# Transformer block with attention mixer and product-key routed expert sums

A Trainium2 kernel in raw Bass, and a series of changes to it. Each change is traced through the code, then its result is given.

The kernel runs a mixer, attention, a residual step, product-key routing and an expert stage over nine tiles of 128 tokens. Each stage is a block of up to five engine queues that are ordered against each other by counting semaphores. In `experts` the loop covers `GT` = 256 steps, two dense groups of 128 weight blocks each: the sync queue loads `uw`, `vw` and `gw` into two-deep slots, the scalar and vector engines split `uw` and `vw` into high and low float32r parts, and the tensor engine runs `hidden` and `down` into PSUM. Beside this, gpsimd issues 384 gathers of expert rows into a six-slot `ring`, and the vector engine dots them, waits for a scalar Gelu and adds them to `accS` in pairs. The steps named in `NSTEP` interleave layer normalisation and output stores with that loop.

## The inputs

The reference program's inputs, by name, type and shape:

~~~text
x_prompt: float32 [1, 128, 1024]
x_sample: float32 [1, 1024, 1024]
cache_ckv: float32 [1, 1, 128, 256]
cache_krope: float32 [1, 1, 128, 64]
c: float32 [1, 1024]
c_ctx: float32 [1024]
w_mod: float32 [1, 1024, 6144]
b_mod: float32 [1, 6144]
w_in: float32 [1, 1024, 1728]
w_s: float32 [1, 4, 128, 128]
b_s: float32 [1, 4, 128]
g_q: float32 [1, 384]
w_qb: float32 [1, 384, 768]
g_kv: float32 [1, 256]
w_kvb: float32 [1, 256, 1024]
w_o: float32 [1, 1024, 1024]
ln1_g: float32 [1, 1024]
ln1_b: float32 [1, 1024]
w_pq: float32 [1, 1024, 2048]
sub_keys: float32 [1, 8, 2, 128, 128]
u_tab: float32 [1, 16384, 1024]
v_tab: float32 [1, 16384, 1024]
ln2_g: float32 [1, 1024]
ln2_b: float32 [1, 1024]
~~~

## The kernel

This version passes the check below. Parts that the changes do not touch are left out, as marked.

~~~python
import math
from contextlib import ExitStack
import numpy as np
import concourse.bass as bass
from concourse import mybir
F32 = mybir.dt.float32
F32R = mybir.dt.float32r
BF16 = mybir.dt.bfloat16
U32 = mybir.dt.uint32
ALU = mybir.AluOpType
ACT = mybir.ActivationFunctionType
AX = mybir.AxisListType
P = 128
D = 1024
DK = D // P
SEQ, DEC, PAST = 128, 1024, 128
T = SEQ + DEC
NT = T // P
G, GD = 4, 128
AW = G * GD
H, NOPE, ROPE, VD = 4, 128, 64, 128
QR, KVR = 384, 256
QK, KK = QR // P, KVR // P
IN_COLS = 2 * AW + QR + KVR + ROPE
Z = ((0, AW), (AW, AW), (2 * AW, QR), (2 * AW + QR, KVR + ROPE))
KT = NT + 1
NKS = (KT - 1) * P
CW = 384
SCALE = 1.0 / math.sqrt(NOPE + ROPE)
PH, NKEY, TOPK = 8, 128, 16
HS = 2 * PH
PAIRS = PH * TOPK
NE = NKEY * NKEY
ALPHA = 2.0 ** 0.25
EPS = 1e-6
GRID_W = 64
LOW = -3.0e38
CT = CW // P
TB = 32
CB = CW // TB
UB = 4
U = 8
STILES = (0, 1, 2)
DENSE = ((3, 4, 5), (6, 7, 8))
NS = len(STILES)
NDB = len(DENSE) * CB
# ... lines 47 to 56 left out
    def __init__(self, eng, sem):
        self.eng, self.sem, self.n = eng, sem, 0
# ... lines 59 to 62 left out
def build(nc, a):
    es = ExitStack()
    used = set()
    def sb(stack, name, shape, dt=F32):
        return stack.enter_context(nc.sbuf_tensor(name, shape, dt))
    def sem(name):
        assert name not in used
        used.add(name)
        return es.enter_context(nc.semaphore(name))
    with es:
        x1_dram = nc.dram_tensor("x1_scratch", [T, D], F32, kind="Internal").ap()
        g_dram = nc.dram_tensor("g_scratch", [NDB, P, NKEY, TB], F32, kind="Internal").ap()
        gate_dram = nc.dram_tensor("gate_scratch", [2, P, D], F32, kind="Internal").ap()
        PS = [es.enter_context(nc.psum_tensor(f"bank{b}", [P, 512], F32)) for b in range(8)]
# ... lines 77 to 99 left out
def mixer_inputs(nc, a, sb, sem, PS, ident, modc, sp1, silu, bmod, aoT, boT, qT, qrT, krT, kT, vv):
    with ExitStack() as c:
# ... lines 102 to 135 left out
        NJ, NW = 2 * DK, 4
# ... lines 137 to 155 left out
            def _(sp):
                sp.dma_start(cond[:, :, :], a["cond"]).then_inc(cl, 16)
                sp.dma_start(bmod[:, :], a["b_mod"]).then_inc(cl, 16)
                sp.dma_start(xt[:, :, :], a["xT"][0, :, :, :]).then_inc(xl, 16)
                sp.dma_start(rot[:, :, :], a["rot"][0, :, :, :]).then_inc(rl, 16)
                with sp.Fori(0, NJ // NW) as j:
                    for k in range(NW):
                        sp.wait_ge(m_used, j * NW + k + 1)
                        sp.dma_start(wm[:, k, :, :], a["w_mod"][j * NW + k, :, :, :]).then_inc(ml[k], 16)
                with sp.Fori(1, NT) as i:
                    sp.wait_ge(h_ready, i)
                    sp.dma_start(xt[:, :, :], a["xT"][i, :, :, :]).then_inc(xl, 16)
                    sp.wait_ge(qr_ready, i)
                    sp.dma_start(rot[:, :, :], a["rot"][i, :, :, :]).then_inc(rl, 16)
            @block.gpsimd
            def _(pool):
                pool.memset(ident[:, :], 0.0).then_inc(id0, 1)
                pool.wait_ge(id0, 1)
                pool.affine_select(out=ident[:, :], in_=ident[:, :], compare_op=ALU.not_equal, fill=1.0,
                                   base=0, pattern=[[-1, P]], channel_multiplier=1).then_inc(id1, 1)
                pool.wait_ge(id1, 1)
# ... lines 177 to 241 left out
            def _(dve):
                dve.wait_ge(cl, 32)
                dve.wait_ge(m_used, NJ + NW)
                bc = bmod[:, 0:NJ].rearrange("p (j o) -> p j o", o=1).to_broadcast([P, NJ, 2])
                dve.tensor_tensor(modc[:, 0:NJ, :], PS[7][:, 0:2 * NJ].rearrange("p (j c) -> p j c", c=2), bc,
                                  ALU.add).then_inc(m_made, 1)
                dve.wait_ge(m_made, 1)
                dve.tensor_scalar(sp1[:, 0, :, :], modc[:, DK:2 * DK, :], 1.0, None, ALU.add).then_inc(mod_ready, 1)
                dve.wait_ge(wl, nw * 16)
                dve_tile(dve, 0, 0)
                with dve.Fori(1, NT) as i:
                    dve_tile(dve, i, 1)
# ... lines 254 to 385 left out
            def _(pe):
                pe.sem_inc(m_used, NW)
                pe.wait_ge(silu_ready, 1)
                pe.wait_ge(id1, 1)
                acc = PS[7][:, 0:2 * NJ].rearrange("p (j c) -> p j c", c=2)
                with pe.Fori(0, NJ // NW) as j:
                    for w in range(NW):
                        pe.wait_ge(ml[w], (j + 1) * 16)
                        for k in range(DK):
                            mm = pe.matmul(acc[:, j * NW + w, :], wm[:, w, k, :], silu[:, k, :],
                                           start=(k == 0), stop=(k == DK - 1))
                        mm.then_inc(m_used, 1)
                pe.wait_ge(wl, nw * 16)
                pe.wait_ge(mod_ready, 1)
                keys(pe, cckT)
                values(pe, cckT)
                project(pe, 0, 0)
                project(pe, 1, 1)
                finish(pe, 0)
                with pe.Fori(0, (NT - 3) // 2) as j:
                    project(pe, j * 2 + 2, 0)
                    finish(pe, j * 2 + 1)
                    project(pe, j * 2 + 3, 1)
                    finish(pe, j * 2 + 2)
                project(pe, NT - 1, 0)
                finish(pe, NT - 2)
                finish(pe, NT - 1)
def attention(nc, a, sb, sem, PS, ident, modc, sp1, silu, bmod, boT, qT, qrT, krT, kT, vv):
    with ExitStack() as c:
# ... lines 415 to 431 left out
        with nc.Block() as block:
            @block.sync
            def _(sp):
                for k in range(2):
                    sp.dma_start(wm[:, k, :, :], a["w_mod"][J0 + k, :, :, :]).then_inc(ml[k], 16)
                with sp.Fori(1, 2 * DK) as j:
                    for k in range(2):
                        sp.wait_ge(m_used, j * 2 + k - 1)
                        sp.dma_start(wm[:, k, :, :], a["w_mod"][j * 2 + (J0 + k), :, :, :]).then_inc(ml[k], 16)
            def inc(nkeys):
                return 3 if nkeys < NKS else 1
# ... lines 443 to 496 left out
            def _(pe):
                pe_tile(pe, 0, P, 0, False)
                with pe.Fori(1, NT) as i:
                    pe_tile(pe, i, NKS, P, True)
# ... lines 501 to 532 left out
            def _(dve):
                dve_tile(dve, 0, P)
                with dve.Fori(1, NT) as i:
                    dve_tile(dve, i, NKS)
                dve.wait_ge(m_used, 4 * DK)
                bc = bmod[:, J0:].rearrange("p (j o) -> p j o", o=1).to_broadcast([P, 4 * DK, 2])
                dve.tensor_tensor(modc[:, J0:, :], PS[7][:, 0:8 * DK].rearrange("p (j c) -> p j c", c=2), bc,
                                  ALU.add).then_inc(m_made, 1)
                dve.wait_ge(m_made, 1)
                dve.tensor_scalar(sp1[:, 1, :, :], modc[:, 4 * DK:5 * DK, :], 1.0, None,
                                  ALU.add).then_inc(mod_ready, 1)
                dve.wait_ge(mod_ready, 1)
            def act_tile(act, i, nkeys):
                nb_ = (nkeys + CW - 1) // CW
                for h in range(H):
# ... lines 548 to 553 left out
                    if nkeys == NKS:
                        act.wait_ge(t_ready, n * 3 + 2)
                        act.wait_ge(t_ev, n * 3 + 1)
                        act.activation(prT[:, t, CW:2 * CW], PS[4][:, 0:CW], ACT.Copy).then_inc(t_ev, 1)
                    act.wait_ge(o_ev, n + 1)
                    act.activation(boT[:, h, bass.ds(i * P, P)], PS[6][:, 0:P], ACT.Copy).then_inc(bo_ev, 1)
            @block.scalar
            def _(act):
                act_tile(act, 0, P)
                with act.Fori(1, NT) as i:
                    act_tile(act, i, NKS)
def residual_one(nc, a, sb, sem, PS, ident, modc, sp1, aoT, boT, big, x1_dram, gate_dram):
    with ExitStack() as c:
# ... lines 567 to 587 left out
        with nc.Block() as block:
            @block.sync
            def _(sp):
                sp.dma_start(w_o[:, :, :], a["w_o"]).then_inc(wl, 16)
                sp.dma_start(ln_g[:, :], a["ln1_g"]).then_inc(wl, 16)
                sp.dma_start(ln_b[:, :], a["ln1_b"]).then_inc(wl, 16)
                sp.dma_start(xt[:, :], a["x"][0:P, :]).then_inc(xl, 16)
                with sp.Fori(1, NT) as i:
                    sp.wait_ge(xa_ready, i)
                    sp.dma_start(xt[:, :], a["x"][bass.ds(i * P, P), :]).then_inc(xl, 16)
                    sp.wait_ge(x1_ready, i)
                    sp.dma_start(x1_dram[bass.ds(i * P - P, P), :], x1[:, :]).then_inc(st1, 16)
                sp.wait_ge(x1_ready, NT)
                sp.dma_start(x1_dram[T - P:T, :], x1[:, :]).then_inc(st1, 16)
                sp.wait_ge(st1, NT * 16)
            @block.gpsimd
            def _(pool):
                pool.memset(ones[:, :], 1.0).then_inc(ones_ready, 1)
            late = gate_rows(5 * DK, 0, gate_l, gcol, ones, modc, ident, PS, g_col, g_mm, g_ev)
            early = gate_rows(2 * DK, 1, gate, gcol, ones, modc, ident, PS, g_col, g_mm, g_ev)
            @block.tensor
            def _(pe):
                late[0](pe)
                early[0](pe)
                pe.wait_ge(wl, 48)
                def mix(i):
                    pe.wait_ge(m_ready, i + 1)
                    pe.wait_ge(bank_read, i)
                    for n in range(2):
                        for k in range(DK):
                            mm = pe.matmul(PS[n][:, :], mc[:, k, :], w_o[:, k, n * 512:(n + 1) * 512],
                                           start=(k == 0), stop=(k == DK - 1))
                    mm.then_inc(mm_ready, 1)
                def turn(i):
                    pe.wait_ge(x1_ready, i + 1)
                    if not (isinstance(i, int) and i == 0):
                        pe.wait_ge(h_ev, i)
                    for k in range(DK):
                        mm = pe.transpose(PS[2 + k // 4][:, (k % 4) * P:(k % 4 + 1) * P], x1[:, k * P:(k + 1) * P],
                                          ident[:, :])
                    mm.then_inc(tr_ready, 1)
                mix(0)
                mix(1)
                turn(0)
                with pe.Fori(2, NT) as i:
                    mix(i)
                    turn(i - 1)
                turn(NT - 1)
            def root(act, i):
                act.wait_ge(ve_ready, i + 1)
                act.activation(sd[:, :], ve[:, :], ACT.Sqrt).then_inc(sd_ready, 1)
# ... lines 639 to 646 left out
            def _(act):
                late[1](act)
                act.wait_ge(g_ev, 4)
                for n in range(2):
                    act.dma_start(gate_dram[n, :, :], gate_l[:, n, :]).then_inc(g_out, 16)
                early[1](act)
                root(act, 0)
                mod_h2(act, 0, 0)
                root(act, 1)
                with act.Fori(2, NT) as i:
                    mod_h2(act, i - 1, 1)
                    root(act, i)
                mod_h2(act, NT - 1, 1)
                act.wait_ge(g_out, 2 * 16)
# ... lines 661 to 663 left out
            def dve_tile(dve, i, m, last=False):
# ... lines 665 to 679 left out
                ch.step(dve.bn_aggr(mv[:, :], st[:, :, :].rearrange("p a b -> p (a b)")))
                dve.tensor_scalar(ve[:, :], mv[:, 1:2], EPS, None, ALU.add).then_inc(ve_ready, 1)
                dve.wait_ge(sd_ready, i + 1)
                ch.step(dve.reciprocal(rs[:, :], sd[:, :]))
# ... lines 684 to 690 left out
            def _(dve):
                dve.wait_ge(ones_ready, 1)
                late[2](dve)
                early[2](dve)
                dve.wait_ge(wl, 48)
                outputs_of(dve, 0)
                dve_tile(dve, 0, 0)
                with dve.Fori(1, NT - 1) as i:
                    dve_tile(dve, i, 1)
                dve_tile(dve, NT - 1, 1, last=True)
def gate_rows(at, before, gate, gcol, ones, modc, ident, PS, g_col, g_mm, g_ev):
    n0, q0 = before * 2 * DK, before * 4
    def pe_part(pe):
# ... lines 704 to 710 left out
    def act_part(act):
        for q in range(2 * DK // 4):
            act.wait_ge(g_mm, n0 + 4 * q + 4)
            m, half = divmod(q, 2)
            act.activation(gate[:, m, half * 512:(half + 1) * 512], PS[7][:, :], ACT.Copy).then_inc(g_ev, 1)
    def dve_part(dve):
        for n in range(2 * DK):
# ... lines 718 to 724 left out
def routing(nc, a, sb, sem, PS, ident, h2T, ids, gS, g_dram):
    with ExitStack() as c:
# ... lines 727 to 747 left out
        e2 = sb(c, "e2", [P, 2, U, P], BF16)
        cb = sb(c, "cb", [P, 2, U, P])
        wg = wbuf[:, :, :, :].rearrange("p b i t -> p b (i t)").rearrange("p b (l d) -> p b l d", l=4)
        eqf = cand[:, :, :, :].rearrange("p h k s -> p (h k s)")
        eq = eqf[:, 0:PH * TOPK * TOPK // 2].bitcast(BF16).rearrange("p (h k s) -> p h k s", h=PH, k=TOPK)
        pick = eqf[:, PH * TOPK * TOPK // 2:].bitcast(BF16).rearrange("p (h k s) -> p h k s", h=PH, k=TOPK)
        wq_in = [sem(f"r_wq{k}") for k in range(2)]
        sub_in, const = sem("r_sub"), sem("r_const")
        wp_mm, wp_a, wp_d = sem("r_wpmm"), sem("r_wpa"), sem("r_wpd")
        s_mm, s_ev, listed, chain = sem("r_smm"), sem("r_sev"), sem("r_listed"), sem("r_chain")
        h2n_mm, h2n_ev = sem("r_h2nmm"), sem("r_h2nev")
        e_in, e_out, o_ready, idx_mm, idx_ev = (sem(f"r_{n}") for n in ("ein", "eout", "o", "idxmm", "idxev"))
        hot, cb_ready, sc_mm, st_ev = (sem(f"r_{n}") for n in ("hot", "cb", "scmm", "stev"))
        st_out = [sem(f"r_stout{k}") for k in range(2)]
        DT = [i for i in range(NT) if i not in STILES]
        NU = P // U
        BU = TB // U
        with nc.Block() as block:
            @block.sync
            def _(sp):
                sp.dma_start(sub[:, :, :], a["sub"]).then_inc(sub_in, 16)
                for q in range(4):
                    if q >= 2:
                        sp.wait_ge(wp_mm, (q - 1) * DK)
                    sp.dma_start(wg[:, q % 2, :, :], a["w_pqT"][q, :, :, :]).then_inc(wq_in[q % 2], 16)
                for b in range(len(DT) * P // TB):
                    sp.wait_ge(st_ev, 2 * BU * (b + 1))
                    sp.dma_start(g_dram[b, :, :, :], wbuf[:, b % 2, :, :]).then_inc(st_out[b % 2], 16)
                for k in range(2):
                    sp.wait_ge(st_out[k], len(DT) * P // TB // 2 * 16)
            @block.gpsimd
            def _(pool):
                pool.iota(k16[:, :, :], pattern=[[1, TOPK], [0, TOPK]], base=0, channel_multiplier=0,
                          allow_small_or_imprecise_dtypes=True).then_inc(const, 1)
                pool.iota(iob[:, :], pattern=[[1, P]], base=0, channel_multiplier=0,
                          allow_small_or_imprecise_dtypes=True).then_inc(const, 1)
            @block.tensor
            def _(pe):
                pe.wait_ge(sub_in, 16)
                for f in range(4 * DK):
# ... lines 788 to 790 left out
                    if f >= 8:
                        pe.wait_ge(wp_d if f % 2 else wp_a, (f - 8) // 2 + 1)
                    for l in range(4):
                        mm = pe.matmul(PS[f % 8][:, l * NKEY:(l + 1) * NKEY], wg[:, q % 2, l, k * P:(k + 1) * P],
# ... lines 795 to 821 left out
                def scatter(i):
                    d = DT.index(i)
                    for x in range(NU):
                        n = d * NU + x
                        pe.wait_ge(hot, n + 1)
                        pe.wait_ge(cb_ready, n + 1)
                        for e in range(2):
                            f = 2 * n + e
                            if f == 0:
                                pe.wait_ge(h2n_ev, NS)
                            if f >= 3:
                                pe.wait_ge(st_ev, f - 2)
                            for t in range(U // 2):
                                k = e * (U // 2) + t
                                mm = pe.matmul(PS[4 + f % 3][:, t * P:(t + 1) * P], cb[:, n % 2, k, :],
                                               ra[:, n % 2, k, :], start=True, stop=True)
                            mm.then_inc(sc_mm, 1)
                def ahead(i):
                    lists(i)
# ... lines 841 to 853 left out
            def _(act):
                for f in range(0, 4 * DK, 2):
                    q, k = divmod(f, DK)
                    act.wait_ge(wp_mm, f + 1)
                    act.activation(wp[:, k, q * 512:(q + 1) * 512], PS[f % 8][:, :], ACT.Copy).then_inc(wp_a, 1)
                def lists(i):
                    if i >= 2:
                        act.wait_ge(listed, i - 1)
                    for q in range(4):
                        act.wait_ge(s_mm, i * 4 + q + 1)
                        act.activation(s[:, i % 2, 4 * q:4 * q + 4, :],
                                       PS[q][:, :].rearrange("p (l k) -> p l k", l=4), ACT.Copy).then_inc(s_ev, 1)
                def natural(n):
                    i = STILES[n]
                    act.wait_ge(h2n_mm, n + 1)
                    act.activation(h2T[:, i, 0:4, :], PS[4][:, :].rearrange("p (k c) -> p k c", k=4), ACT.Copy)
                    act.activation(h2T[:, i, 4:8, :], PS[5][:, :].rearrange("p (k c) -> p k c", k=4),
                                   ACT.Copy).then_inc(h2n_ev, 1)
                def exps(i):
                    act.wait_ge(e_in, i + 1)
                    act.activation(ex[:, :, :], fs[:, :, :], ACT.Exp).then_inc(e_out, 1)
                def turn(i):
                    d = DT.index(i)
                    act.wait_ge(idx_mm, d + 1)
                    if d >= 2:
                        act.wait_ge(hot, NU * (d - 1))
                    act.activation(idxb[:, d % 2, :, :], PS[7][:, 0:2 * P].rearrange("p (w t) -> p w t", w=2), ACT.Copy)
                    act.activation(wf[:, d % 2, :], PS[7][:, 2 * P:3 * P], ACT.Copy).then_inc(idx_ev, 1)
                def staged(n):
                    block_no = n // BU
                    if block_no >= 2 and n % BU == 0:
                        act.wait_ge(st_out[block_no % 2], (block_no // 2) * 16)
                    for e in range(2):
                        f = 2 * n + e
                        act.wait_ge(sc_mm, f + 1)
                        at = (n % BU) * U + e * (U // 2)
                        act.activation(wbuf[:, block_no % 2, :, at:at + U // 2].rearrange("p i t -> p t i"),
                                       PS[4 + f % 3][:, :].rearrange("p (t i) -> p t i", t=U // 2),
                                       ACT.Copy).then_inc(st_ev, 1)
                def scatter(i):
                    d = DT.index(i)
                    act.wait_ge(idx_ev, d + 1)
                    for x in range(NU):
                        n = d * NU + x
                        act.wait_ge(hot, n + 1)
                        if n >= 2:
                            act.wait_ge(sc_mm, 2 * (n - 1))
                        for k in range(U):
                            tok = x * U + k
                            ins = act.activation(cb[:, n % 2, k, :], e2[:, n % 2, k, :], ACT.Copy,
                                                 scale=wf[:, d % 2, tok:tok + 1])
                        ins.then_inc(cb_ready, 1)
                        if x:
                            staged(n - 1)
# ... lines 908 to 924 left out
            def _(dve):
# ... lines 926 to 948 left out
                def heads(i):
                    b = i % 2
                    if i - 2 in DT:
                        dve.wait_ge(idx_mm, DT.index(i - 2) + 1)
                    pair = top[:, :, :].rearrange("p (h w) k -> p h w k", w=2)
                    dve.tensor_copy(itb[:, :, :], ti[:, :, :])
# ... lines 955 to 975 left out
                    dve.tensor_tensor(fs[:, :, :], fs[:, :, :],
                                      sm[:, :].rearrange("p (h o) -> p h o", o=1).to_broadcast([P, PH, TOPK]),
                                      ALU.subtract).then_inc(e_in, 1)
                    ch.step(dve.tensor_copy(abb[:, :, :, :], ab[:, :, :, :]))
                    for w in range(2):
# ... lines 981 to 1002 left out
                def scatter(i):
                    d = DT.index(i)
                    dve.wait_ge(idx_ev, d + 1)
                    for x in range(NU):
                        n = d * NU + x
                        if n >= 2:
                            dve.wait_ge(sc_mm, 2 * (n - 1))
                            dve.wait_ge(cb_ready, n - 1)
                        at = idxb[:, d % 2, :, x * U:(x + 1) * U]
                        io = iob[:, :].rearrange("p (o k) -> p o k", o=1).to_broadcast([P, U, P])
# ... lines 1013 to 1015 left out
                        dve.tensor_tensor(ra[:, n % 2, :, :], io,
                                          at[:, 0, :].rearrange("p (t o) -> p t o", o=1).to_broadcast([P, U, P]),
                                          ALU.is_equal).then_inc(hot, 1)
                for i in range(NT):
                    lists(i)
                    heads(i)
                    if i - 1 in DT:
                        scatter(i - 1)
                scatter(NT - 1)
def experts(nc, a, sb, sem, PS, big, h2T, ids, gS, x1_dram, g_dram, gate_dram):
    NEt = NE // P
    ND = len(DENSE)
    GT = ND * NEt
    R = 6
    NK = NS * P
    PAIR = [(g * 4) // 5 if (g * 4) // 5 != ((g - 1) * 4) // 5 else None for g in range(GT)]
    PAIR = [b if b is None or b < NK // 2 else None for b in PAIR]
    NORM = [*DENSE[0], *STILES, *DENSE[1]]
    NSTEP = {NEt + 2: 0, NEt + 8: 1, NEt + 14: 2, GT - 13: 3, GT - 9: 4, GT - 5: 5}
    with ExitStack() as c:
        hR = sb(c, "hR", [P, DK, CW], F32R)
        hL = sb(c, "hL", [P, DK, CW], F32R)
        uw = sb(c, "uw", [P, 2, DK, P])
        vw = sb(c, "vw", [P, 2, D])
        uR = sb(c, "uR", [P, 2, DK, P], F32R)
        uL = sb(c, "uL", [P, 2, DK, P], F32R)
        vR = sb(c, "vR", [P, 2, D], F32R)
        vL = sb(c, "vL", [P, 2, D], F32R)
        gw = sb(c, "gw", [P, 2, CB, UB, TB])
        ga = sb(c, "ga", [P, 2, CW])
# ... lines 1046 to 1059 left out
        def whole(i):
            return h2T[:, i, :, :].rearrange("p k c -> p (k c)")
        ln_g, ln_b, x1b = (whole(i) for i in DENSE[0])
        rD = [whole(i) for i in DENSE[1]]
        late = [uw[:, 0, :, :].rearrange("p k c -> p (k c)"), uw[:, 1, :, :].rearrange("p k c -> p (k c)"), vw[:, 0, :]]
        def x1_of(n):
            return late[n - 2 * CT] if n >= 2 * CT else x1b
        def r_of(n):
            return accS[:, n - CT, :] if CT <= n < 2 * CT else rD[n % CT]
        u_in, v_in, g_in = ([sem(f"f_{n}{k}") for k in range(2)] for n in ("u", "v", "g"))
        ring_in = [sem(f"f_ring{k}") for k in range(R)]
        ln_in, x1_in, y_out = sem("f_ln"), sem("f_x1"), sem("f_yout")
        h_r, h_l, u_r, u_l, v_r, v_l = (sem(f"f_{n}") for n in ("hr", "hl", "ur", "ul", "vr", "vl"))
        a_mm, a_ev, c_f, c_r, c_l, v_mm, acc_read = (sem(f"f_{n}") for n in (
            "amm", "aev", "cf", "cr", "cl", "vmm", "accr"))
        u_dot, s_gelu, c_mul, v_done = (sem(f"f_{n}") for n in ("udot", "sgelu", "cmul", "vdone"))
        chain, r_ready, x1_used, ve_ready, sd_ready, n_ready, y_mul, y_ready = (sem(f"f_{n}") for n in (
            "chain", "r", "x1u", "ve", "sd", "n", "ym", "y"))
        A, ACC = PS[0:2], PS[2:8]
        with nc.Block() as block:
            @block.sync
            def _(sp):
                def load_x1(n):
                    if n:
                        sp.wait_ge(x1_used, n)
                    sp.dma_start(x1_of(n), x1_dram[NORM[n] * P:(NORM[n] + 1) * P, :]).then_inc(x1_in, 16)
                def store_y(n):
                    sp.wait_ge(y_ready, n + 1)
                    sp.dma_start(a["y"][NORM[n] * P:(NORM[n] + 1) * P, :], r_of(n)).then_inc(y_out, 16)
                def load_v(g):
                    if g >= 2:
                        sp.wait_ge(v_l, g - 1)
                    sp.dma_start(vw[:, g % 2, :], a["v"][g % NEt, :, :]).then_inc(v_in[g % 2], 16)
                for g in range(GT):
                    m = g % NEt
                    if g >= 2:
                        sp.wait_ge(u_l, g - 1)
                    sp.dma_start(uw[:, g % 2, :, :], a["u"][m, :, :, :]).then_inc(u_in[g % 2], 16)
                    if g >= 2:
                        load_v(g - 2)
                    if g % UB == 0:
                        b, n = g // UB, g // NEt
                        if b >= 2:
                            sp.wait_ge(c_f, UB * (b - 1))
                        sp.dma_start(gw[:, b % 2, :, :, :].rearrange("p c u t -> p c (u t)"),
                                     g_dram[n * CB:(n + 1) * CB, :, m:m + UB, :].rearrange(
                                         "c p u t -> p c (u t)")).then_inc(g_in[b % 2], 16)
                    if g == NEt // 2:
                        sp.wait_ge(h_l, 2)
                        for dst, src in ((ln_g, a["ln2_g"]), (ln_b, a["ln2_b"]), (gate_0[:, :], gate_dram[0, :, :]),
                                         (gate_1, gate_dram[1, :, :])):
                            sp.dma_start(dst, src).then_inc(ln_in, 16)
                    if g - 1 in NSTEP:
                        load_x1(NSTEP[g - 1])
                    if g - 9 in NSTEP:
                        store_y(NSTEP[g - 9])
                load_v(GT - 2)
                load_v(GT - 1)
                store_y(NSTEP[GT - 9])
                store_y(NSTEP[GT - 5])
                sp.wait_ge(u_l, GT)
                sp.wait_ge(v_l, GT)
                sp.wait_ge(x1_used, 2 * CT)
                for n in range(2 * CT, 3 * CT):
                    sp.dma_start(x1_of(n), x1_dram[NORM[n] * P:(NORM[n] + 1) * P, :]).then_inc(x1_in, 16)
                for n in range(2 * CT, 3 * CT):
                    store_y(n)
                sp.wait_ge(y_out, NT * 16)
            @block.gpsimd
            def _(pool):
                def gather(k):
                    if k >= R:
                        pool.wait_ge(v_done, k - R + 1)
                    pool.indirect_dma_start(
                        out=ring[:, k % R, :], out_offset=None, in_=a["uv"],
                        in_offset=bass.IndirectOffsetOnAxis(ap=ids[:, k // P, k % P:k % P + 1], axis=0)).then_inc(
                            ring_in[k % R], 16)
                def norm(n):
                    y = r_of(n)
                    pool.wait_ge(n_ready, n + 1)
                    pool.tensor_tensor(y, y, ln_g, ALU.mult).then_inc(y_mul, 1)
                    pool.wait_ge(y_mul, n + 1)
                    pool.tensor_tensor(y, y, ln_b, ALU.add).then_inc(y_ready, 1)
                for k in range(R):
                    gather(k)
                for g in range(GT):
                    b = PAIR[g]
                    if b is not None:
                        for k in range(2 * b + R, min(2 * b + R + 2, NK)):
                            gather(k)
                    if g - 1 in NSTEP:
                        norm(NSTEP[g - 1])
                for n in range(2 * CT, 3 * CT):
                    norm(n)
            @block.tensor
            def _(pe):
                def hidden(g):
                    t, n = g % 2, g // NEt
                    pe.wait_ge(u_l, g + 1)
                    if g >= 2:
                        pe.wait_ge(a_ev, g - 1)
                    for k in range(DK):
                        if g % NEt == 0 and k % 4 == 0:
                            pe.wait_ge(h_l, 2 * n + k // 4 + 1)
                        for w, h in ((uR, hR), (uR, hL), (uL, hR)):
                            mm = pe.matmul(A[t][:, 0:CW], w[:, t, k, :], h[:, k, :],
                                           start=(k == 0 and w is uR and h is hR),
                                           stop=(k == DK - 1 and w is uL))
                    mm.then_inc(a_mm, 1)
                def down(g):
                    t, n, m = g % 2, g // NEt, g % NEt
                    pe.wait_ge(c_l, g + 1)
                    pe.wait_ge(v_l, g + 1)
                    if m == 0 and n:
                        pe.wait_ge(acc_read, n)
                    for tt in range(CT):
                        for w, v in ((cR, vR), (cR, vL), (cL, vR)):
                            for half in range(2):
                                mm = pe.matmul(ACC[2 * tt + half][:, :], w[:, t, tt * P:(tt + 1) * P],
                                               v[:, t, half * 512:(half + 1) * 512],
                                               start=(m == 0 and w is cR and v is vR),
                                               stop=(m == NEt - 1 and w is cL))
                    mm.then_inc(v_mm, 1)
                for g in range(-2, GT):
                    turned = (g + 2) % NEt == 0 and g >= 0
                    if turned:
                        down(g)
                    if g + 2 < GT:
                        hidden(g + 2)
                    if g >= 0 and not turned:
                        down(g)
            def gelu_pair(act, b):
                act.wait_ge(u_dot, 2 * b + 2)
                at = slice(2 * b % 8, 2 * b % 8 + 2)
                act.activation(gl[:, at], av[:, at], ACT.Gelu).then_inc(s_gelu, 1)
            def root(act, n):
                act.wait_ge(ve_ready, n + 1)
                act.activation(sd[:, :], ve[:, :], ACT.Sqrt).then_inc(sd_ready, 1)
            @block.scalar
            def _(act):
                def split_h(n):
                    if n:
                        act.wait_ge(a_mm, n * NEt)
                    i = DENSE[n][0]
                    for half in range(2):
                        ks = slice(4 * half, 4 * half + 4)
                        act.activation(hR[:, ks, :].rearrange("p k (t c) -> p k t c", t=CT),
                                       h2T[:, i:i + CT, ks, :].rearrange("p t k c -> p k t c"),
                                       ACT.Copy).then_inc(h_r, 1)
                split_h(0)
                for g in range(-3, GT):
                    if g >= 0 and (g + 2) % NEt == 0 and g + 2 < GT:
                        split_h((g + 2) // NEt)
                    x = g + 1
                    if 0 <= x < GT:
                        act.wait_ge(c_f, x + 1)
                        if x >= 2:
                            act.wait_ge(v_mm, x - 1)
                        act.activation(cR[:, x % 2, :], ga[:, x % 2, :], ACT.Copy).then_inc(c_r, 1)
                    x = g + 1
                    if 0 <= x < GT:
                        act.wait_ge(v_in[x % 2], (x // 2 + 1) * 16)
                        if x >= 2:
                            act.wait_ge(v_mm, x - 1)
                        act.activation(vR[:, x % 2, :], vw[:, x % 2, :], ACT.Copy).then_inc(v_r, 1)
                    if g >= 0 and PAIR[g] is not None:
                        gelu_pair(act, PAIR[g])
                    x = g + 3
                    if x < GT:
                        act.wait_ge(u_in[x % 2], (x // 2 + 1) * 16)
                        if x >= 2:
                            act.wait_ge(a_mm, x - 1)
                        act.activation(uR[:, x % 2, :, :], uw[:, x % 2, :, :], ACT.Copy).then_inc(u_r, 1)
                    x = g + 2
                    if 0 <= x < GT:
                        act.wait_ge(a_mm, x + 1)
                        if x >= 2:
                            act.wait_ge(c_l, x - 1)
                        act.activation(ga[:, x % 2, :], A[x % 2][:, 0:CW], ACT.Gelu).then_inc(a_ev, 1)
                    if g in NSTEP:
                        root(act, NSTEP[g])
                for n in range(2 * CT, 3 * CT):
                    root(act, n)
            @block.vector
            def _(dve):
                ch = Chain(dve, chain)
                def split_h(n):
                    i = DENSE[n][0]
                    for half in range(2):
                        ks = slice(4 * half, 4 * half + 4)
                        dve.wait_ge(h_r, 2 * n + half + 1)
                        dve.tensor_tensor(hL[:, ks, :].rearrange("p k (t c) -> p k t c", t=CT),
                                          h2T[:, i:i + CT, ks, :].rearrange("p t k c -> p k t c"),
                                          hR[:, ks, :].bitcast(F32).rearrange("p k (t c) -> p k t c", t=CT),
                                          ALU.subtract).then_inc(h_l, 1)
                def dot_pair(b):
                    for k in (2 * b, 2 * b + 1):
                        dve.wait_ge(ring_in[k % R], (k // R + 1) * 16)
                        dve.tensor_tensor_reduce(out=ring[:, k % R, 0:D], in0=ring[:, k % R, 0:D],
                                                 in1=whole(STILES[k // P]), scale=1.0, scalar=0.0, op0=ALU.mult,
                                                 op1=ALU.add, accum_out=av[:, k % 8:k % 8 + 1]).then_inc(u_dot, 1)
                def add_pair(b):
                    at = slice(2 * b % 8, 2 * b % 8 + 2)
                    t, j = divmod(2 * b, P)
                    dve.wait_ge(s_gelu, b + 1)
                    dve.tensor_tensor(cs[:, at], gl[:, at], gS[:, t, j:j + 2], ALU.mult).then_inc(c_mul, 1)
                    dve.wait_ge(c_mul, b + 1)
                    for k in (2 * b, 2 * b + 1):
                        one = cs[:, k % 8:k % 8 + 1]
                        if k % P == 0:
                            dve.tensor_scalar(accS[:, t, :], ring[:, k % R, D:2 * D], one, None,
                                              ALU.mult).then_inc(v_done, 1)
                        else:
                            dve.wait_ge(v_done, k)
                            dve.scalar_tensor_tensor(accS[:, t, :], ring[:, k % R, D:2 * D], one, accS[:, t, :],
                                                     ALU.mult, ALU.add).then_inc(v_done, 1)
                def read_sums(n):
                    dve.wait_ge(v_mm, (n + 1) * NEt)
                    dve.wait_ge(ln_in, 64)
                    if n:
                        dve.wait_ge(y_out, CT * 16)
                    for t in range(CT):
                        for half in range(2):
                            sl = slice(half * 512, (half + 1) * 512)
                            ins = dve.tensor_tensor(rD[t][:, sl], gate_1[:, sl], ACC[2 * t + half][:, :], ALU.mult)
                    ins.then_inc(acc_read, 1)
                    dve.wait_ge(acc_read, n + 1)
                def norm_in(n):
                    y = r_of(n)
                    if CT <= n < 2 * CT:
                        dve.wait_ge(v_done, (n - CT + 1) * P)
                        ch.step(dve.tensor_tensor(y, y, gate_1 if NORM[n] else gate_0[:, :], ALU.mult))
                    dve.wait_ge(x1_in, (n + 1) * 16 if n < 2 * CT else 3 * CT * 16)
                    dve.scalar_tensor_tensor(y, x1_of(n), ALPHA, y, ALU.mult, ALU.add).then_inc(x1_used, 1)
                    dve.wait_ge(x1_used, n + 1)
# ... lines 1295 to 1297 left out
                    ch.step(dve.bn_aggr(mv[:, :], st[:, :, :].rearrange("p a b -> p (a b)")))
                    dve.tensor_scalar(ve[:, :], mv[:, 1:2], EPS, None, ALU.add).then_inc(ve_ready, 1)
                def norm_out(n):
                    y = r_of(n)
                    dve.wait_ge(sd_ready, n + 1)
                    ch.step(dve.reciprocal(rs[:, :], sd[:, :]))
                    dve.tensor_scalar(y, y, mv[:, 0:1], rs[:, 0:1], ALU.subtract, ALU.mult).then_inc(n_ready, 1)
                    dve.wait_ge(n_ready, n + 1)
                split_h(0)
                for g in range(-3, GT):
                    if g >= 0 and (g + 2) % NEt == 0 and g + 2 < GT:
                        split_h((g + 2) // NEt)
                    if g and g % NEt == 0:
                        read_sums(g // NEt - 1)
                    b = PAIR[g] if g >= 0 else None
                    if b is not None:
                        dot_pair(b)
                    x = g + 1
                    if 0 <= x < GT:
                        dve.wait_ge(c_r, x + 1)
                        dve.tensor_tensor(cL[:, x % 2, :], ga[:, x % 2, :], cR[:, x % 2, :].bitcast(F32),
                                          ALU.subtract).then_inc(c_l, 1)
                        dve.wait_ge(v_r, x + 1)
                        dve.tensor_tensor(vL[:, x % 2, :], vw[:, x % 2, :], vR[:, x % 2, :].bitcast(F32),
                                          ALU.subtract).then_inc(v_l, 1)
                    x = g + 3
                    if x < GT:
                        dve.wait_ge(u_r, x + 1)
                        dve.tensor_tensor(uL[:, x % 2, :, :], uw[:, x % 2, :, :], uR[:, x % 2, :, :].bitcast(F32),
                                          ALU.subtract).then_inc(u_l, 1)
                    if b is not None:
                        add_pair(b)
                    x = g + 2
                    if 0 <= x < GT:
                        if x % UB == 0:
                            dve.wait_ge(g_in[x // UB % 2], (x // UB // 2 + 1) * 16)
                        dve.wait_ge(a_ev, x + 1)
                        gv = ga[:, x % 2, :].rearrange("p (c t) -> p c t", c=CB)
                        dve.tensor_tensor(gv, gv, gw[:, x // UB % 2, :, x % UB, :], ALU.mult).then_inc(c_f, 1)
                    if g - 1 in NSTEP:
                        norm_out(NSTEP[g - 1])
                    if g in NSTEP:
                        norm_in(NSTEP[g])
                read_sums(ND - 1)
                for n in range(2 * CT, 3 * CT):
                    norm_in(n)
                    norm_out(n)
SHAPES = {"y": [T, D], "new_ckv": [SEQ, KVR], "new_krope": [SEQ, ROPE]}
def kernel(x_prompt, x_sample, cache_ckv, cache_krope, c, c_ctx, w_mod, b_mod, w_in, w_s, b_s,
           g_q, w_qb, g_kv, w_kvb, w_o, ln1_g, ln1_b, w_pq, sub_keys, u_tab, v_tab, ln2_g, ln2_b):
    import concourse.bacc as bacc
    from concourse.bass_utils import run_bass_kernel_spmd
    def rows(w, k):
        return w.reshape(k, P, -1).transpose(1, 0, 2)
    def every_row(v):
        return np.broadcast_to(v.reshape(1, -1), (P, v.size))
# ... lines 1354 to 1397 left out
    for name, v in arrays.items():
        v = np.ascontiguousarray(v)
        ins[f"in_{name}"] = v
        aps[name] = nc.dram_tensor(f"in_{name}", v.shape, mybir.dt.from_np(v.dtype), kind="ExternalInput").ap()
    for name, shape in SHAPES.items():
        aps[name] = nc.dram_tensor(f"out_{name}", shape, F32, kind="ExternalOutput").ap()
# ... lines 1404 to 1409 left out
~~~

## The check

Each version is built for the chip and then run in the instruction-level simulator with its race detector on. The run must end, and the outputs must be finite and agree with the reference within bounds. A version can fail by a data race (a PSUM bank conflict among them), a semaphore race, a deadlock, NaN or inf, wrong values, a read of memory that it has not written, or a refusal by the build. The simulator fills memory that was never written with NaN and refuses most reads of bytes that still belong to an earlier tile.

## Change 1, to the kernel above

~~~diff
--- before.py
+++ after.py
@@ -1111,12 +1111,10 @@
                             sp.dma_start(dst, src).then_inc(ln_in, 16)
                     if g - 1 in NSTEP:
                         load_x1(NSTEP[g - 1])
-                    if g - 9 in NSTEP:
-                        store_y(NSTEP[g - 9])
-                load_v(GT - 2)
-                load_v(GT - 1)
-                store_y(NSTEP[GT - 9])
-                store_y(NSTEP[GT - 5])
+                    if g - 7 in NSTEP:
+                        store_y(NSTEP[g - 7])
+                for at in (GT - 5,):
+                    store_y(NSTEP[at])
                 sp.wait_ge(u_l, GT)
                 sp.wait_ge(v_l, GT)
                 sp.wait_ge(x1_used, 2 * CT)
~~~

The tail calls `load_v(GT - 2)` and `load_v(GT - 1)` are removed, and `store_y` is issued seven steps after its norm step instead of nine, with only the `GT - 5` one of these stores left after the loop. Two things are to be checked: whether `v_in` still reaches every count that the `vR` copies wait for, and whether each `store_y` is issued exactly once, after a `y_ready` that does not depend on later loads.

The sync loop calls `load_v(g - 2)` for `g` from 2 to 255, since `GT` is 2 * 128 = 256. That loads blocks 0 to 253. Even blocks 0 to 252 are 127 loads of 16, so `v_in[0]` ends at 2032. On the scalar queue, step 253 has `x = 254` and waits `v_in[x % 2]` for (254 // 2 + 1) * 16 = 2048. Blocks 254 and 255 came only from the two removed calls.

The stores fall at sync steps 137, 143, 149, 250 and 254, and `GT - 5` issues the sixth, so each is issued once. `norm_out` for a step s ends vector step s + 1, which needs `uw` through block s + 4, loaded before sync step s + 7. This place holds.

The first place does not. The `vR` copy of block 254 never starts, so `v_r` stays at 254. The vector engine waits for 255, `v_l` stays at 254, and `down(254)` waits for `v_l` 255. The sync queue stops at `sp.wait_ge(v_l, GT)`, and gpsimd waits on `n_ready` for 7, behind `read_sums(1)`.

Verdict: it deadlocks.

Result: the version deadlocked.

~~~text
DeadlockException: Deadlock detected!
simulate(): machine quiescent with 50 timeline(s) still parked — deadlock:
  core 0 I-10251: parked on SemWait { wait: SyncWait { sync_type: semaphore, id: 240, ant_name: Some("f_n"), wait_mode: sem_ge_imm, wait_value: Some(7), wait_reg: None }, receive_overhead_ns: 35 }
  core 0 I-10253: parked on DeviceAcquire { device: Engine { engine: Pool, component: WAIT_STAGE }, role: OTHER, parts: DeviceParts { mask: 65535, mode: 0 } }
  core 0 I-10255: parked on DeviceAcquire { device: Engine { engine: Pool, component: WAIT_STAGE }, role: OTHER, parts: DeviceParts { mask: 65535, mode: 0 } }
  core 0 I-10257: parked on DeviceAcquire { device: Engine { engine: Pool, component: WAIT_STAGE }, role: OTHER, parts: DeviceParts { mask: 65535, mode: 0 } }
[cut]
~~~

## Change 2, to the kernel above

This one passes the check and is taken as given; a later change starts from it.

~~~diff
--- before.py
+++ after.py
@@ -1070,8 +1070,8 @@
         ring_in = [sem(f"f_ring{k}") for k in range(R)]
         ln_in, x1_in, y_out = sem("f_ln"), sem("f_x1"), sem("f_yout")
         h_r, h_l, u_r, u_l, v_r, v_l = (sem(f"f_{n}") for n in ("hr", "hl", "ur", "ul", "vr", "vl"))
-        a_mm, a_ev, c_f, c_r, c_l, v_mm, acc_read = (sem(f"f_{n}") for n in (
-            "amm", "aev", "cf", "cr", "cl", "vmm", "accr"))
+        a_mm, a_ev, c_f, c_r, c_l, v_mm, acc_done, acc_read = (sem(f"f_{n}") for n in (
+            "amm", "aev", "cf", "cr", "cl", "vmm", "acc", "accr"))
         u_dot, s_gelu, c_mul, v_done = (sem(f"f_{n}") for n in ("udot", "sgelu", "cmul", "vdone"))
         chain, r_ready, x1_used, ve_ready, sd_ready, n_ready, y_mul, y_ready = (sem(f"f_{n}") for n in (
             "chain", "r", "x1u", "ve", "sd", "n", "ym", "y"))
~~~

## Change 3, to the kernel above

~~~diff
--- before.py
+++ after.py
@@ -1086,17 +1086,14 @@
                 def store_y(n):
                     sp.wait_ge(y_ready, n + 1)
                     sp.dma_start(a["y"][NORM[n] * P:(NORM[n] + 1) * P, :], r_of(n)).then_inc(y_out, 16)
-                def load_v(g):
+                for g in range(GT):
+                    t, m = g % 2, g % NEt
+                    if g >= 2:
+                        sp.wait_ge(u_l, g - 1)
+                    sp.dma_start(uw[:, t, :, :], a["u"][m, :, :, :]).then_inc(u_in[t], 16)
                     if g >= 2:
                         sp.wait_ge(v_l, g - 1)
-                    sp.dma_start(vw[:, g % 2, :], a["v"][g % NEt, :, :]).then_inc(v_in[g % 2], 16)
-                for g in range(GT):
-                    m = g % NEt
-                    if g >= 2:
-                        sp.wait_ge(u_l, g - 1)
-                    sp.dma_start(uw[:, g % 2, :, :], a["u"][m, :, :, :]).then_inc(u_in[g % 2], 16)
-                    if g >= 2:
-                        load_v(g - 2)
+                    sp.dma_start(vw[:, t, :], a["v"][m, :, :]).then_inc(v_in[t], 16)
                     if g % UB == 0:
                         b, n = g // UB, g // NEt
                         if b >= 2:
@@ -1111,12 +1108,10 @@
                             sp.dma_start(dst, src).then_inc(ln_in, 16)
                     if g - 1 in NSTEP:
                         load_x1(NSTEP[g - 1])
-                    if g - 9 in NSTEP:
-                        store_y(NSTEP[g - 9])
-                load_v(GT - 2)
-                load_v(GT - 1)
-                store_y(NSTEP[GT - 9])
-                store_y(NSTEP[GT - 5])
+                    if g - 7 in NSTEP:
+                        store_y(NSTEP[g - 7])
+                for at in (GT - 5,):
+                    store_y(NSTEP[at])
                 sp.wait_ge(u_l, GT)
                 sp.wait_ge(v_l, GT)
                 sp.wait_ge(x1_used, 2 * CT)
~~~

The sync queue now loads `vw` for block `g` directly after `uw` for block `g` instead of two steps later, and issues `store_y` seven steps after its norm step. Two things are to be checked: whether the wait `v_l >= g - 1` is always met without a load queued behind it, and whether every `store_y` is issued exactly once, on a `y_ready` that needs no later load.

At sync step `g`, `sp.wait_ge(v_l, g - 1)` asks for the `vL` of block `g - 2`, which the vector engine makes at its step `g - 3`, ahead of that step's `uL`. Up to there it has used `uw` through block `g - 1`, and `vw` and `gw` through block `g - 2`, all issued at sync steps before `g`. So nothing behind the wait is needed. `vL` itself waited on `v_r`, so both readers of slot `t` are done and one load per parity is in flight; the Trainium skill, "DMA: Bandwidth & Descriptors", says only the full 16 means landed. Each parity gets 128 loads, 2048 in `v_in[t]`, the highest count waited for.

`NSTEP` holds 130, 136, 142, 243, 247 and 251. `g - 7` meets the first five at 137, 143, 149, 250 and 254; 251 + 7 lies past the loop, and `GT - 5` covers it once. For a step s, `x1` loads at sync step s + 1, and `norm_out` ends vector step s + 1, needing `uw` through s + 4. Both precede sync step s + 7, so `y_ready` arrives.

Verdict: it passes the check.

Result: the version passed the check.

## Change 4, to the kernel above

~~~diff
--- before.py
+++ after.py
@@ -1216,20 +1216,21 @@
                         if x >= 2:
                             act.wait_ge(v_mm, x - 1)
                         act.activation(cR[:, x % 2, :], ga[:, x % 2, :], ACT.Copy).then_inc(c_r, 1)
+                    x = g + 3
+                    if x < GT:
+                        act.wait_ge(u_in[x % 2], (x // 2 + 1) * 16)
+                        if x >= 2:
+                            act.wait_ge(a_mm, x - 1)
+                        act.activation(uR[:, x % 2, :, :], uw[:, x % 2, :, :], ACT.Copy).then_inc(u_r, 1)
                     x = g + 1
                     if 0 <= x < GT:
                         act.wait_ge(v_in[x % 2], (x // 2 + 1) * 16)
                         if x >= 2:
                             act.wait_ge(v_mm, x - 1)
                         act.activation(vR[:, x % 2, :], vw[:, x % 2, :], ACT.Copy).then_inc(v_r, 1)
-                    if g >= 0 and PAIR[g] is not None:
-                        gelu_pair(act, PAIR[g])
-                    x = g + 3
-                    if x < GT:
-                        act.wait_ge(u_in[x % 2], (x // 2 + 1) * 16)
-                        if x >= 2:
-                            act.wait_ge(a_mm, x - 1)
-                        act.activation(uR[:, x % 2, :, :], uw[:, x % 2, :, :], ACT.Copy).then_inc(u_r, 1)
+                    b = PAIR[g] if g >= 0 else None
+                    if b:
+                        gelu_pair(act, b - 1)
                     x = g + 2
                     if 0 <= x < GT:
                         act.wait_ge(a_mm, x + 1)
~~~

On the scalar engine, the `uR` copy moves ahead of the `vR` copy, and `gelu_pair` runs for pair `b - 1` instead of the current pair. Two things are to be checked: whether `s_gelu` reaches the count `add_pair(b)` waits for without the scalar queue first needing a `c_f` that follows that `add_pair`, and whether `gelu_pair` is issued for pair `NK // 2 - 1`.

`PAIR[0]` is 0, `PAIR[1]` is `None` and `PAIR[2]` is 1. On the scalar queue `if b:` is false at step 0, so the first call is `gelu_pair(act, 0)` at step 2. The vector engine still calls `add_pair(b)` with the current pair, so at step 0 `add_pair(0)` waits `s_gelu` for 1. In that step `add_pair` stands before the `gv` multiply that raises `c_f`; vector steps -2 and -1 raised it to 2, for blocks 0 and 1.

Scalar step 1 begins with `cR` for `x = 2` and waits `c_f` for 3. That third count is the multiply queued behind `add_pair(0)`. So the vector engine waits for a Gelu of scalar step 2, and the scalar engine waits at step 1 for the vector engine. `uL` of block 3 left `u_l` at 4, so `hidden(4)` and the sync queue wait for 5, and gpsimd's gather 6 waits `v_done` for 1.

At the second place, `b` ends at 191, so pair 191 gets no Gelu and `s_gelu` would end at 191 against 192. That is step 239, long after step 0.

Verdict: it deadlocks.

Result: the version deadlocked.

~~~text
DeadlockException: Deadlock detected!
simulate(): machine quiescent with 17 timeline(s) still parked — deadlock:
  core 0 I-10413: parked on SemWait { wait: SyncWait { sync_type: semaphore, id: 221, ant_name: Some("f_ul"), wait_mode: sem_ge_imm, wait_value: Some(5), wait_reg: None }, receive_overhead_ns: 12 }
  core 0 I-22077: parked on SemWait { wait: SyncWait { sync_type: semaphore, id: 226, ant_name: Some("f_cf"), wait_mode: sem_ge_imm, wait_value: Some(3), wait_reg: None }, receive_overhead_ns: 4 }
  core 0 I-25550: parked on SemWait { wait: SyncWait { sync_type: semaphore, id: 232, ant_name: Some("f_sgelu"), wait_mode: sem_ge_imm, wait_value: Some(1), wait_reg: None }, receive_overhead_ns: 7 }
[cut]
~~~

## Change 5, on top of change 2

~~~diff
--- before.py
+++ after.py
@@ -1030,6 +1030,7 @@
     NK = NS * P
     PAIR = [(g * 4) // 5 if (g * 4) // 5 != ((g - 1) * 4) // 5 else None for g in range(GT)]
     PAIR = [b if b is None or b < NK // 2 else None for b in PAIR]
+    LAST = PAIR.index(NK // 2 - 1)
     NORM = [*DENSE[0], *STILES, *DENSE[1]]
     NSTEP = {NEt + 2: 0, NEt + 8: 1, NEt + 14: 2, GT - 13: 3, GT - 9: 4, GT - 5: 5}
     with ExitStack() as c:
@@ -1142,11 +1143,15 @@
                     pool.tensor_tensor(y, y, ln_b, ALU.add).then_inc(y_ready, 1)
                 for k in range(R):
                     gather(k)
-                for g in range(GT):
-                    b = PAIR[g]
-                    if b is not None:
-                        for k in range(2 * b + R, min(2 * b + R + 2, NK)):
-                            gather(k)
+                for g in range(-1, GT):
+                    if g + 1 < GT:
+                        pool.wait_ge(v_r, g + 2)
+                        pool.tensor_tensor(vL[:, (g + 1) % 2, :], vw[:, (g + 1) % 2, :],
+                                           vR[:, (g + 1) % 2, :].bitcast(F32), ALU.subtract).then_inc(v_l, 1)
+                    b = PAIR[g] if g >= 0 else None
+                    if b is not None and b >= 1 and 2 * b + 5 < NK:
+                        gather(2 * b + 4)
+                        gather(2 * b + 5)
                     if g - 1 in NSTEP:
                         norm(NSTEP[g - 1])
                 for n in range(2 * CT, 3 * CT):
@@ -1238,6 +1243,8 @@
                         act.activation(ga[:, x % 2, :], A[x % 2][:, 0:CW], ACT.Gelu).then_inc(a_ev, 1)
                     if g in NSTEP:
                         root(act, NSTEP[g])
+                    if g == LAST:
+                        gelu_pair(act, NK // 2 - 1)
                 for n in range(2 * CT, 3 * CT):
                     root(act, n)
             @block.vector
@@ -1274,7 +1281,7 @@
                             dve.scalar_tensor_tensor(accS[:, t, :], ring[:, k % R, D:2 * D], one, accS[:, t, :],
                                                      ALU.mult, ALU.add).then_inc(v_done, 1)
                 def read_sums(n):
-                    dve.wait_ge(v_mm, (n + 1) * NEt)
+                    dve.wait_ge(acc_done, n + 1)
                     dve.wait_ge(ln_in, 64)
                     if n:
                         dve.wait_ge(y_out, CT * 16)
@@ -1309,24 +1316,21 @@
                         split_h((g + 2) // NEt)
                     if g and g % NEt == 0:
                         read_sums(g // NEt - 1)
-                    b = PAIR[g] if g >= 0 else None
-                    if b is not None:
-                        dot_pair(b)
                     x = g + 1
                     if 0 <= x < GT:
                         dve.wait_ge(c_r, x + 1)
                         dve.tensor_tensor(cL[:, x % 2, :], ga[:, x % 2, :], cR[:, x % 2, :].bitcast(F32),
                                           ALU.subtract).then_inc(c_l, 1)
-                        dve.wait_ge(v_r, x + 1)
-                        dve.tensor_tensor(vL[:, x % 2, :], vw[:, x % 2, :], vR[:, x % 2, :].bitcast(F32),
-                                          ALU.subtract).then_inc(v_l, 1)
+                    b = PAIR[g] if g >= 0 else None
+                    if b is not None:
+                        dot_pair(b)
                     x = g + 3
                     if x < GT:
                         dve.wait_ge(u_r, x + 1)
                         dve.tensor_tensor(uL[:, x % 2, :, :], uw[:, x % 2, :, :], uR[:, x % 2, :, :].bitcast(F32),
                                           ALU.subtract).then_inc(u_l, 1)
-                    if b is not None:
-                        add_pair(b)
+                    if b:
+                        add_pair(b - 1)
                     x = g + 2
                     if 0 <= x < GT:
                         if x % UB == 0:
@@ -1334,6 +1338,8 @@
                         dve.wait_ge(a_ev, x + 1)
                         gv = ga[:, x % 2, :].rearrange("p (c t) -> p c t", c=CB)
                         dve.tensor_tensor(gv, gv, gw[:, x // UB % 2, :, x % UB, :], ALU.mult).then_inc(c_f, 1)
+                    if b == NK // 2 - 1:
+                        add_pair(b)
                     if g - 1 in NSTEP:
                         norm_out(NSTEP[g - 1])
                     if g in NSTEP:
~~~

The `vL` subtraction moves to gpsimd, `add_pair` and the gathers are rescheduled, `gelu_pair` gains a call at `LAST`, and `read_sums` waits on `acc_done` instead of `v_mm`. Two things are to be checked: whether the `LAST` call keeps one Gelu per pair and no write of `gl` unordered with `add_pair`, and whether `acc_done` reaches `n + 1` once the sums in `ACC` are complete.

At `LAST` = 239 the scalar queue already issues `gelu_pair(act, PAIR[g])` for pair 191, which raises `s_gelu` to 192. The added `gelu_pair(act, NK // 2 - 1)` writes the same `gl[:, 6:8]` and raises it to 193. `add_pair(191)` waits only for 192, so its read of `gl` is unordered with the second write. That is a data race, but at step 239.

`read_sums(0)` is called at vector step 128 and waits `acc_done` for 1. The sums end with `down(127)`, whose `mm.then_inc(v_mm, 1)` raises `v_mm` to 128; `acc_done` stays at 0, since the version it starts from only declares it. The lines of `experts` left out after that declaration lie in `norm_in`, first called at step 130, behind `read_sums(0)` on the same queue.

So the vector engine stops before `ins.then_inc(acc_read, 1)`. `down(128)` has `m` = 0 and `n` = 1 and waits `acc_read` for 1. The tensor engine waits for the vector engine, and the vector engine for a count that stays at 0. Step 128 comes before 239, so this is met before the race.

Verdict: it deadlocks.

Result: the version deadlocked.

~~~text
DeadlockException: Deadlock detected!
simulate(): machine quiescent with 41 timeline(s) still parked — deadlock:
  core 0 I-16751: parked on DeviceAcquire { device: Engine { engine: PE, component: WAIT_STAGE }, role: OTHER, parts: DeviceParts { mask: 65535, mode: 0 } }
  core 0 I-16751: parked on SemWait { wait: SyncWait { sync_type: semaphore, id: 231, ant_name: Some("f_accr"), wait_mode: sem_ge_imm, wait_value: Some(1), wait_reg: None }, receive_overhead_ns: 29 }
  core 0 I-16752: parked on DeviceAcquire { device: Engine { engine: PE, component: WAIT_STAGE }, role: OTHER, parts: DeviceParts { mask: 65535, mode: 0 } }
  core 0 I-16753: parked on DeviceAcquire { device: Engine { engine: PE, component: WAIT_STAGE }, role: OTHER, parts: DeviceParts { mask: 65535, mode: 0 } }
[cut]
~~~
